# A change to a kernel

A Trainium2 kernel in raw Bass for eight cores. Each change is traced through the code before it is run; then its result is given, and at the end why.

## The reference

~~~python
import math
import jax, jax.numpy as jnp
from jax import lax
import numpy as np
D_MODEL = 1024
BATCH = 1
SEQ = 16384
DEPTH = 1
DEC_BATCH = 2
DEC_SEQ = 8192
PAST_LEN = 128
N_GROUPS = 3
WINDOWS = (128, 512, 2048)
DILATIONS = (1, 4, 16)
HEADS_PER_GROUP = 8
HEAD_DIM = 64
ATTN_WIDTH = HEADS_PER_GROUP * HEAD_DIM
QKV_WIDTH = N_GROUPS * ATTN_WIDTH
CONV_WIDTH = 512
CONV_K = 3
N_BRANCH = 2
IN_WIDTH = 3 * QKV_WIDTH + ATTN_WIDTH + 4 * CONV_WIDTH + N_BRANCH * D_MODEL
RMS_EPS = 1e-6
NEG_BIG = -1e30
kernel_name = "hybrid_dilated_attn_shortconv_encoder"
def _alibi_slopes():
    n = N_GROUPS * HEADS_PER_GROUP
    s = 2.0 ** (-8.0 * np.arange(1, n + 1) / n)
    return jnp.asarray(s.astype(np.float32).reshape(N_GROUPS, HEADS_PER_GROUP))
def _split_points():
    sizes = [QKV_WIDTH, QKV_WIDTH, QKV_WIDTH, ATTN_WIDTH,
             CONV_WIDTH, CONV_WIDTH, CONV_WIDTH, CONV_WIDTH, N_BRANCH * D_MODEL]
    return [int(v) for v in np.cumsum(sizes)[:-1]]
def _rmsnorm(x, g):
    xf = x.astype(jnp.float32)
    y = xf * lax.rsqrt(jnp.mean(xf * xf, axis=-1, keepdims=True) + RMS_EPS) * g.astype(jnp.float32)
    return y.astype(x.dtype)
def _dilated_band_attention(q, k, v, dil, radius, slopes):
    B, S, H, Dh = q.shape
    L = S // dil
    blk = radius
    nb = -(-L // blk)
    Lp = nb * blk
    def to_res(t):
        return t.reshape(B, L, dil, H, Dh).transpose(0, 2, 1, 3, 4)
    qr, kr, vr = to_res(q), to_res(k), to_res(v)
    qb = jnp.pad(qr, ((0, 0), (0, 0), (0, Lp - L), (0, 0), (0, 0))).reshape(B, dil, nb, blk, H, Dh)
    def key_windows(t):
        tp = jnp.pad(t, ((0, 0), (0, 0), (blk, blk + Lp - L), (0, 0), (0, 0)))
        tb = tp.reshape(B, dil, nb + 2, blk, H, Dh)
        return jnp.concatenate([tb[:, :, :-2], tb[:, :, 1:-1], tb[:, :, 2:]], axis=3)
    kw, vw = key_windows(kr), key_windows(vr)
    s = jnp.einsum('brnqhd,brnkhd->brhnqk', qb, kw,
                   preferred_element_type=jnp.float32) * (1.0 / math.sqrt(Dh))
    n_idx = jnp.arange(nb)[:, None, None]
    qpos = n_idx * blk + jnp.arange(blk)[None, :, None]
    kpos = (n_idx - 1) * blk + jnp.arange(3 * blk)[None, None, :]
    rel = jnp.abs(kpos - qpos)
    valid = (rel <= radius) & (kpos >= 0) & (kpos < L)
    dist = (rel * dil).astype(jnp.float32)
    bias = -slopes[:, None, None, None] * dist[None]
    s = jnp.where(valid, s + bias, NEG_BIG)
    m = jnp.max(s, axis=-1, keepdims=True)
    p = jnp.exp(s - m)
    den = jnp.sum(p, axis=-1)
    o = jnp.einsum('brhnqk,brnkhd->brnqhd', p, vw.astype(jnp.float32))
    o = o / jnp.transpose(den, (0, 1, 3, 4, 2))[..., None]
    lse = (m[..., 0] + jnp.log(den)).transpose(0, 1, 3, 4, 2)
    o = o.reshape(B, dil, Lp, H, Dh)[:, :, :L].transpose(0, 2, 1, 3, 4).reshape(B, S, H, Dh)
    lse = lse.reshape(B, dil, Lp, H)[:, :, :L].transpose(0, 2, 1, 3).reshape(B, S, H)
    return o, lse
def _layer(x, norm_g, w_in, b_gate, conv_w, w_attn_out, w_conv_out, w_o):
    B, S, _ = x.shape
    hn = _rmsnorm(x, norm_g)
    proj = jnp.einsum('bsd,de->bse', hn, w_in)
    q, k, v, z_a, hc, gb, gc, z_b, g = jnp.split(proj, _split_points(), axis=-1)
    shp = (B, S, N_GROUPS, HEADS_PER_GROUP, HEAD_DIM)
    q, k, v = q.reshape(shp), k.reshape(shp), v.reshape(shp)
    slopes = _alibi_slopes()
    outs, lses = [], []
    for gi in range(N_GROUPS):
        dil = DILATIONS[gi]
        radius = WINDOWS[gi] // (2 * dil)
        o, l = _dilated_band_attention(q[:, :, gi], k[:, :, gi], v[:, :, gi], dil, radius, slopes[gi])
        outs.append(o)
        lses.append(l)
    wts = jax.nn.softmax(jnp.stack(lses), axis=0)
    attn = jnp.einsum('gbsh,gbshd->bshd', wts, jnp.stack(outs))
    attn = attn.reshape(B, S, ATTN_WIDTH).astype(x.dtype)
    a = jnp.einsum('bsc,cd->bsd', jax.nn.silu(z_a) * attn, w_attn_out)
    u = gc * hc
    up = jnp.pad(u, ((0, 0), (1, 1), (0, 0)))
    conv = conv_w[0] * up[:, :-2] + conv_w[1] * up[:, 1:-1] + conv_w[2] * up[:, 2:]
    c = jnp.einsum('bsc,cd->bsd', jax.nn.silu(z_b) * (gb * conv), w_conv_out)
    gates = jax.nn.sigmoid(g + b_gate)
    g_a, g_c = jnp.split(gates, N_BRANCH, axis=-1)
    merged = g_a * a + g_c * c
    return x + jnp.einsum('bsd,de->bse', merged, w_o)
def setup_inputs(seed: int = 0) -> dict:
    key = jax.random.key(seed)
    ks = jax.random.split(key, 10)
    f32 = jnp.float32
    x_prompt = jax.random.normal(ks[0], (BATCH, SEQ, D_MODEL), f32)
    x_sample = jax.random.normal(ks[1], (DEC_BATCH, DEC_SEQ, D_MODEL), f32)
    norm_g = 1.0 + 0.02 * jax.random.normal(ks[2], (DEPTH, D_MODEL), f32)
    w_in = jax.random.normal(ks[3], (DEPTH, D_MODEL, IN_WIDTH), f32) * D_MODEL ** -0.5
    b_gate = 0.01 * jax.random.normal(ks[4], (DEPTH, N_BRANCH * D_MODEL), f32)
    conv_w = jax.random.normal(ks[5], (DEPTH, CONV_K, CONV_WIDTH), f32) * CONV_K ** -0.5
    w_attn_out = jax.random.normal(ks[6], (DEPTH, ATTN_WIDTH, D_MODEL), f32) * ATTN_WIDTH ** -0.5
    w_conv_out = jax.random.normal(ks[7], (DEPTH, CONV_WIDTH, D_MODEL), f32) * CONV_WIDTH ** -0.5
    w_o = jax.random.normal(ks[8], (DEPTH, D_MODEL, D_MODEL), f32) * D_MODEL ** -0.5
    final_g = 1.0 + 0.02 * jax.random.normal(ks[9], (D_MODEL,), f32)
    return {"x_prompt": x_prompt, "x_sample": x_sample, "norm_g": norm_g, "w_in": w_in,
            "b_gate": b_gate, "conv_w": conv_w, "w_attn_out": w_attn_out,
            "w_conv_out": w_conv_out, "w_o": w_o, "final_g": final_g}
def reference(x_prompt, x_sample, norm_g, w_in, b_gate, conv_w, w_attn_out, w_conv_out, w_o, final_g):
    hp, hs = x_prompt, x_sample
    for l in range(DEPTH):
        hp = _layer(hp, norm_g[l], w_in[l], b_gate[l], conv_w[l], w_attn_out[l], w_conv_out[l], w_o[l])
        hs = _layer(hs, norm_g[l], w_in[l], b_gate[l], conv_w[l], w_attn_out[l], w_conv_out[l], w_o[l])
    y_prompt = _rmsnorm(hp, final_g)
    y_sample = _rmsnorm(hs, final_g)
    return (y_prompt, y_sample)
~~~

## The kernel

This version passes the check below. Parts that the changes do not touch are left out, as marked.

~~~python
import contextlib
import heapq
import numpy as np
import ml_dtypes
import concourse.bass as bass
import concourse.mybir as mybir
from concourse.bass_utils import run_bass_kernel_spmd
F32 = mybir.dt.float32
BF16 = mybir.dt.bfloat16
AF = mybir.ActivationFunctionType
ALU = mybir.AluOpType
NCORES = 8
D = 1024
# ... lines 14 to 17 left out
WIN = 4096
# ... lines 19 to 21 left out
VB_T = 192
# ... lines 23 to 58 left out
class Ref:
    __slots__ = ("a", "cells", "n")
    def __init__(self, a, cells, n):
        self.a = a
        self.cells = cells
        self.n = n
class Buf:
# ... lines 66 to 70 left out
    def ap(self, col, dims, p0=0, npart=128):
        key = (col, tuple(map(tuple, dims)), p0, npart)
        if key not in self.memo:
            starts = np.array([col])
            for st, n in dims[:-1]:
                starts = (starts[:, None] + st * np.arange(n)[None, :]).ravel()
            st, n = dims[-1]
            if st == 1:
                lo = (self.byte0 + starts * self.isz) // self.cell
                hi = (self.byte0 + (starts + n) * self.isz - 1) // self.cell
                cells = {c for a, b in zip(lo.tolist(), hi.tolist()) for c in range(a, b + 1)}
            else:
                starts = (starts[:, None] + st * np.arange(n)[None, :]).ravel()
                cells = set(((self.byte0 + starts * self.isz) // self.cell).tolist())
            a = bass.AP(self.t, self.off + p0 * self.ps + col, [[self.ps, npart]] + [list(d) for d in dims])
            self.memo[key] = Ref(a, frozenset((self.space, c) for c in cells), int(np.prod([d[1] for d in dims])))
        return self.memo[key]
    def cols(self, c0, n, p0=0, npart=128):
        return self.ap(c0, [[1, n]], p0, npart)
# ... lines 90 to 93 left out
class Recorder:
# ... lines 95 to 99 left out
    def add(self, engs, fns, cost, reads, writes, dma=None):
        o = Op()
        o.i, o.fns, o.cost, o.dma = len(self.ops), fns, cost, dma
# ... lines 103 to 105 left out
        rc = set().union(*[r.cells for r in reads]) if reads else set()
        wc = set().union(*[w.cells for w in writes]) if writes else set()
        lastw, readers = self.lastw, self.readers
        for c in rc:
            w = lastw.get(c)
            if w is not None:
# ... lines 112 to 114 left out
        for c in wc:
            w = lastw.get(c)
            if w is not None:
                deps.add(w)
            deps.update(readers.get(c, ()))
        for c in rc:
            readers.setdefault(c, []).append(o.i)
# ... lines 122 to 125 left out
        self.ops.append(o)
        return o
    def schedule(self, window):
        ops = self.ops
        for o in ops:
            o.succ = []
        for o in ops:
            o.nd = len(o.deps)
            o.ready = 0.0
            for d in o.deps:
                ops[d].succ.append(o.i)
        names = ("pe", "act", "dve", "pool", "sp")
        free = dict.fromkeys(names, 0.0)
# ... lines 139 to 145 stand in the diff
                cand[n].append(o)
        for o in ops:
            if o.nd == 0:
                offer(o)
        while len(order) < len(ops):
            while done[low]:
                low += 1
            best = None
            for n in names:
                lim = low + window
                t0 = None
                for o in cand[n]:
                    if o.i <= lim:
                        t = max(free[n], o.ready)
                        if t0 is None or t < t0:
                            t0 = t
                if t0 is None:
                    continue
                pick = min((o for o in cand[n] if o.i <= lim and o.ready <= t0), key=lambda o: o.i)
                if best is None or (t0, pick.i) < best[:2]:
                    best = (t0, pick.i, n, pick)
            t0, _, n, o = best
            for m in o.engs:
                cand[m].remove(o)
            o.eng = n
            cost = o.cost[o.engs.index(n)] if isinstance(o.cost, tuple) else o.cost
            o.start = t0
# ... lines 173 to 181 stand in the diff
            order.append(o)
            for s in o.succ:
                q = ops[s]
                lat = 0.0 if o.dma is not None else LAT[n] if (q.engs != (n,) or n == "pe") else 0.06
                if n == "pe" and q.engs == ("pe",):
                    lat = 0.0
                q.ready = max(q.ready, o.end + lat)
                q.nd -= 1
# ... lines 190 to 192 left out
    def assign(self, order, n_sp, n_pool):
# ... lines 194 to 196 left out
        ring = {"sp": 0, "pool": 0}
        size = {"sp": n_sp, "pool": n_pool}
        known = {n: {} for n in ("pe", "act", "dve", "pool", "sp")}
        clock = {}
        last = {}
        for o in order:
            k = known[o.eng]
            need = []
            deps = [ops[d] for d in o.deps]
            if o.dma is not None:
                name = "d_%s%d" % (o.eng, ring[o.eng] % size[o.eng])
                ring[o.eng] += 1
                if name in last:
                    deps.append(last[name])
# ... lines 211 to 213 left out
            else:
                count[o.eng] += 1
# ... lines 216 to 235 left out
def build_program():
# ... lines 237 to 240 left out
    gvec = nc.dram_tensor("gvec", [D], F32, kind="ExternalInput")
# ... lines 242 to 249 left out
    with contextlib.ExitStack() as es:
# ... lines 251 to 253 left out
        hnT_t = sb("hnT", [128, 8 * WIN], BF16)
# ... lines 255 to 263 left out
        ps_t = es.enter_context(nc.psum_tensor("ps", [128, 4096], F32))
# ... lines 265 to 269 left out
        hnT = Buf("hnT", 128, 0, hnT_t[:], 2)
# ... lines 271 to 279 left out
        def yb(kb, nbytes, dt):
            lo = int(kb * 1024)
            assert lo % 32 == 0 and lo + nbytes <= YB, (kb, nbytes)
            a = Y_t[:, lo // 2:(lo + nbytes) // 2]
            if dt == F32:
                a = a.bitcast(F32)
            return Buf("Y", 128, lo, a, 4 if dt == F32 else 2)
        bankv = [Buf("ps", 2048, 2048 * b, ps_t[:, 512 * b:512 * (b + 1)], 4) for b in range(8)]
        bankb = [Buf("ps", 2048, 2048 * b, ps_t[:, 512 * b:512 * (b + 1)].bitcast(BF16), 2) for b in range(8)]
        bank2 = [Buf("ps", 2048, 2048 * b, ps_t[:, 512 * b:512 * (b + 2)], 4) for b in range(7)]
        gattn = yb(0, 16384, BF16)
        gconv = yb(16, 16384, BF16)
        ktV = [yb(32, 8192, BF16), yb(56, 8192, BF16)]
        qtV = [yb(40, 4096, BF16), yb(64, 4096, BF16)]
        vbV = [yb(44, 12288, BF16), yb(68, 12288, BF16)]
        vbF = [yb(44, 12288, F32), yb(68, 12288, F32)]
        accV = yb(80, 16384, F32)
        prV = [yb(96 + 4 * i, 4096, BF16) for i in range(2)]
        rscV = [yb(104 + 2 * i, 2048, F32) for i in range(2)]
        thV = [yb(108 + 2 * i, 2048, F32) for i in range(2)]
        thL = thV + [yb(116.5, 2048, F32), yb(54, 2048, F32)]
        vtV = yb(112, 5120, BF16)
        uV = yb(32, 8320, F32)
        gzV = yb(40.25, 8192, F32)
        hcsV = [yb(48.25 + 2 * i, 2048, F32) for i in range(2)]
        thbV = [yb(112 + 2 * i, 2048, F32) for i in range(2)]
        caV = yb(56, 8192, F32)
        conv_buf = [(uV, gzV, hcsV, thbV, caV),
                    (yb(56, 8320, F32), yb(64.5, 8192, F32), [yb(72.5 + 2 * i, 2048, F32) for i in range(2)],
                     [yb(76.5, 2048, F32), yb(117, 2048, F32)], yb(104, 8192, F32))]
        mergedV = yb(32, 32768, BF16)
        tgaV = [yb(64 + 4 * i, 2048, F32) for i in range(2)]
        tgcV = [yb(66 + 4 * i, 2048, F32) for i in range(2)]
        woV = yb(72, 16384, BF16)
        gb0 = yb(0, 4096, F32)
        xt0 = [yb(k, 4096, F32) for k in (4, 8, 12, 20)]
        xt0e = xt0 + [yb(k, 4096, F32) for k in (84, 88, 92)]
# ... lines 317 to 325 stand in the diff
        jk3 = yb(20, 2048, BF16)
        xt3 = [[yb(k, 4096, F32) for k in ks] for ks in ((104, 108, 0, 4, 8, 12, 16, 64, 68), (104, 0, 4, 8, 12, 24, 28))]
        def c_act(n):
            return 0.17 + n * 0.00084
        def c_dve(n):
            return 0.16 + n * 0.00107
        def c_dve2(n):
            return 0.15 + n * 0.00053
        def act(out, in_, func, scale=1.0, bias=None, accum=None):
            kw = {}
            rd, wr = [in_], [out]
            if bias is not None:
                kw["bias"] = bias.a
                rd.append(bias)
            if accum is not None:
                kw["accum_out"] = accum.a
                wr.append(accum)
            R.add("act", [lambda e: e.activation(out=out.a, in_=in_.a, func=func, scale=scale, **kw)],
                  c_act(in_.n) + (0.2 if accum is not None else 0), rd, wr)
        def tt(out, a, b, op, fast=False, eng="dve"):
            R.add(eng, [lambda e: e.tensor_tensor(out=out.a, in0=a.a, in1=b.a, op=op)],
                  c_dve2(out.n) if fast else c_dve(out.n), [a, b], [out])
        def stt(out, a, scalar, b, op0, op1, eng="dve"):
            rd = [a, b]
            sc = scalar
            if isinstance(scalar, Ref):
                rd.append(scalar)
                sc = scalar.a
            R.add(eng, [lambda e: e.scalar_tensor_tensor(out=out.a, in0=a.a, scalar=sc, in1=b.a, op0=op0, op1=op1)],
                  c_dve(out.n), rd, [out])
        def ts(eng, out, a, s1, s2, op0, op1=None, cost=None):
            rd = [a]
            sc1 = s1
            if isinstance(s1, Ref):
# ... lines 360 to 364 left out
        def copy(out, in_, engs=("act", "dve"), dcost=None):
            if isinstance(engs, str):
                engs = (engs,)
            costs = tuple(c_act(in_.n) if n == "act" else (dcost or c_dve(in_.n)) for n in engs)
            o = R.add(engs, None, costs, [in_], [out])
            def fn(e):
                if o.eng == "act":
                    return e.activation(out=out.a, in_=in_.a, func=AF.Copy)
                return e.tensor_copy(out=out.a, in_=in_.a)
            o.fns = [fn]
# ... lines 375 to 400 left out
        def transposes(pairs, writes):
            rd = {id(i): i for _, i in pairs}
            fns = [(lambda e, o=o, i=i: e.transpose(out=o.a, in_=i.a, identity=ident.a)) for o, i in pairs]
            R.add("pe", fns, 0.0575 * len(pairs), list(rd.values()) + [ident], writes)
        def dma(q, out, in_, reads, writes, us, kind="d"):
            return R.add(q, [lambda e: e.dma_start(out=out, in_=in_)], 0.45 if q == "sp" else 0.6, reads, writes, (kind, us))
        def dma_tr(out, in_, us):
            R.add("sp", [lambda e: e.dma_start_transpose(out=out.a, in_=in_.a)], 1.3, [in_], [out], ("t", us))
        def dram_ref(name, i):
            return Ref(None, frozenset([(name, i)]), 0)
        def runs(h, i0, n):
            out = []
            while n:
# ... lines 414 to 418 left out
                else:
                    out.append([pos, ln])
                i0 += ln
                n -= ln
            return out
        def own0(h):
            return 64 + 128 * h
        def own_rhs(h, kt, c):
            b = kt * WIN + 1024 * c
# ... lines 428 to 434 stand in the diff
        def conv_group(h, ct):
            return 1 if (h, ct) == (0, 0) else 24 * h + 12 + ct
        seq = [None] * 48
        for h in range(NHALF):
            for u, (hp, g) in enumerate(UNITS):
                grp = [c + g * 512 + hp * 128 for c in (C_Q, C_K, C_V)]
                if u % 3 == 1 and hp > 0:
                    grp.append(C_ZA + (hp - 1) * 128)
                if u == 11:
                    grp.append(C_ZA + 3 * 128)
                seq[unit_group(h, u)] = grp
            for ct in range(4):
                seq[conv_group(h, ct)] = [c + ct * 128 for c in (C_HC, C_GC, C_GB, C_ZB)]
            for dt_ in range(8):
                seq[24 * h + 16 + dt_] = [C_G + dt_ * 128, C_G + 1024 + dt_ * 128, INW + dt_ * 128]
        wst = {"i": 0}
        PLACE = {2: (1, 0, 3)}
        def wload(k, js=range(4), after=(), behind=None):
            if k >= len(seq):
                return
            assert wst["i"] - 1 <= k <= wst["i"]
            wst["i"] = k + 1
            for j in js:
                if j >= len(seq[k]):
                    continue
                col = seq[k][j]
                s = wslot(k, j)
                src = bass.AP(wblk, (col // 128) * 128 * 1024, [[1024, 128], [1, 1024]])
                o = wbf.cols(s * 1024, 1024)
                d = dma("pool", o.a, src, list(after), [o], 1.7)
                if behind is not None:
                    d.deps.add(behind.i)
        def wslot(k, j):
            assert wst["i"] > k
            return 4 * (k % 2) + PLACE.get(k, range(4))[j]
        def w_lhsT(s, kt):
            return wbf.cols(s * 1024 + kt * 128, 128)
        ring = {"r": tuple(range(8)), "i": 0, "at": dict.fromkeys(range(8), 0)}
# ... lines 473 to 476 left out
        def next_bank(among=None):
            return use_bank(min(among or ring["r"], key=lambda b: (ring["at"][b], b)))
# ... lines 479 to 484 left out
        def proj_own(bk, s, h, c, by_block=False):
            if by_block:
                for j in range(4):
                    proj(bk, s, [(lambda kt: hnT.cols(kt * WIN + (4 * c + j) * 256 + 64, 128),
# ... lines 489 to 492 left out
        def stat_pair(np_=128):
            c0 = 2 * (R_stat["i"] % 16)
            R_stat["i"] += 1
            return stat.cols(c0, 1, 0, np_), stat.cols(c0 + 1, 1, 0, np_)
        def root(ms, rs, np_=128):
            mh = cf.cols(CF_MH, 1, 0, np_)
            R.add("pool", [lambda e: e.tensor_tensor(out=rs.a, in0=ms.a, in1=mh.a, op=ALU.pow)], 0.65, [ms, mh], [rs])
            return rs
        def rms_stat(src, junk, np_=128):
            ms, rs = stat_pair(np_)
            act(junk, src, AF.Square, scale=1.0 / 32, accum=ms)
            ts("pool", ms, ms, EPS, None, ALU.add, cost=0.25)
            return root(ms, rs, np_)
# ... lines 506 to 510 left out
        def ln_tile(loads, dsts, xts, xns, gb, junk, bank, after=(), kind="late"):
            xt, xn = oldest(xts), oldest(xns)
            x_all, n_all = xt.cols(0, 1024), xn.cols(0, 1024)
            parts = [dram_ref("part%d" % xt.byte0, k) for k in range(len(loads))]
            for k, (row0, dims, p0, np_) in enumerate(loads):
                o = xt.cols(0, 1024, p0, np_)
                d = dma("sp", o.a, bass.AP(xw, row0 * D, [[st * D, n] for st, n in dims] + [[1, D]]), list(after),
                        [o if k == 0 else parts[k]], 1.7 * np_ / 128, kind)
                if k == 0:
                    first, waits = d, d.deps
                else:
# ... lines 522 to 527 stand in the diff
                    dma_tr(buf.ap(col, [[step, 8], [1, n]]), xn.cols(0, 1024, p0, n), 0.01 * n)
                return first
            pb = bankb[bank]
            transposes([(pb.cols(kt * 128, 128), xn.cols(kt * 128, 128)) for kt in range(8)], [pb.cols(0, 1024)])
            for hcol, hd, pcol, pd in dsts:
                copy(hnT.ap(hcol, [[WIN, 8]] + hd), pb.ap(pcol, [[128, 8]] + pd))
            return first
        def load_vec(v, buf):
            o = buf.cols(0, 1024)
            dma("sp", o.a, bass.AP(v, 0, [[0, 128], [1, D]]), [], [o], 1.7)
        def ln_own(p, bank):
            return ln_tile([(16 * 64 + R16[p], [(16, 128)], 0, 128)], [(p * 256 + 64, [[1, 128]], 0, [[1, 128]])],
                    xt0e, xn0, gb0, jk0, bank, kind="d")
        def ln_span(c, i0s, n, bank):
            loads = [(16 * i0 + c, [(16, n), (4, 4)], 4 * n * k, 4 * n) for k, i0 in enumerate(i0s)]
            dsts = [(1024 * c + i0, [[256, 4], [1, n]], 4 * n * k, [[1, 4], [4, n]]) for k, i0 in enumerate(i0s)]
            ln_tile(loads, dsts, xt0, xn0, gb0, jk0, bank)
        def ln_beside():
            (pa, _), (pb, _) = runs(0, own0(0) + 128, 1) + runs(0, own0(0) - 1, 1)
            copy(ex.ap(0, [[3, 8], [1, 2]]), hnT.ap(pa, [[WIN, 8], [15 * 256 + pb - pa, 2]]), "dve", dcost=0.2)
            xt, xn = oldest(xt0), oldest(xn0)
            x1, n1 = xt.cols(0, 1024, 0, 1), xn.cols(0, 1024, 0, 1)
            dma("sp", x1.a, bass.AP(xw, 16 * (own0(1) + 128) * D, [[D, 1], [1, D]]), [], [x1], 0.1)
            rs = rms_stat(x1, jk0.cols(0, 1024, 0, 1), 1)
            stt(n1, x1, rs, gb0.cols(0, 1024, 0, 1), ALU.mult, ALU.mult)
            pb_ = bankb[ln_bank()]
            one1 = cbf.cols(384, 1, 0, 1)
            R.add("pe", [(lambda e, kt=kt: e.transpose(out=pb_.cols(2 * kt, 1).a, in_=xn.cols(128 * kt, 128, 0, 1).a,
                                                       identity=one1.a)) for kt in range(8)],
                  0.45, [n1, one1], [pb_.cols(0, 1024)])
            copy(ex.ap(2, [[3, 8]]), pb_.ap(0, [[2, 8]]), "dve", dcost=0.2)
# ... lines 559 to 574 left out
        def carry(h, g, hp, par):
# ... lines 576 to 579 left out
            t0, kdims = tile_dims(g, h == 1, 128)
            _, vdims = tile_dims(g, h == 1, VB_T)
# ... lines 582 to 588 left out
        def pieces(h, g, hp, par, k, by_block=(), vt=vtV):
# ... lines 590 to 594 left out
            def setup():
# ... lines 596 to 598 left out
                t0 = {0: h, 1: h, 2: 16 * h}[g]
# ... lines 600 to 618 left out
            def tr(t0s, cols):
                def f():
                    bk = next_bank()
                    pb = bankb[bk]
# ... lines 623 to 736 left out
        def flat(h, u, k):
            hp, g = UNITS[u]
# ... lines 739 to 741 left out
        def group(g, par, es_, c, first):
# ... lines 743 to 768 left out
            def values(phase):
                mms = []
                for wide in (True, False):
                    for x in range(4):
                        _, lo, hi = tiles(x)
                        for rt in range(2):
                            hh = rt ^ phase
                            t = (1 - rt) if wide else rt
                            c0 = 0 if wide else 64 * rt
                            n = 128 if wide else 64
                            first = wide and x == 0 and phase == 0
# ... lines 780 to 801 left out
        def step(grp):
# ... lines 803 to 812 left out
            if grp is not None:
                grp[1]()
        finc = {"i": 0}
        def fin_gate(h, sza, cc, th):
            bk = next_bank()
            bv = bankv[bk].cols(0, 512)
            proj_own(bk, sza, h, cc)
            act(th, bv, AF.Tanh, scale=0.5)
            stt(th, th, 1.0, bv, ALU.add, ALU.mult)
        def fin_rest(hp, cc, th):
            rsc = rscV[finc["i"] % 2]
            finc["i"] += 1
            ca, cb = cc * 512, NOWN + cc * 512
            copy(rsc.cols(0, 512, 0, 64), accV.cols(ca, 512, 64, 64), "act")
            copy(rsc.cols(0, 512, 64, 64), accV.cols(cb, 512, 0, 64), "act")
# ... lines 828 to 830 left out
            for p0, c0 in ((0, ca), (64, cb)):
                r = rsc.cols(0, 512, p0, 64)
                tt(r, accV.cols(c0, 512, p0, 64), r, ALU.mult)
            stt(gattn.cols(hp * NOWN + cc * 512, 512), rsc.cols(0, 512), 0.5, th, ALU.mult, ALU.mult)
        def fin_both(h, hp, sza, cc):
            th = thV[cc % 2].cols(0, 512)
            fin_gate(h, sza, cc, th)
            fin_rest(hp, cc, th)
        def load_et(i, after=()):
            o = etv.cols((i % 2) * 1536, 1536)
            dma("sp", o.a, bass.AP(et_d, (i % 4) * 128 * 1536, [[1536, 128], [1, 1536]]), list(after), [o], 1.25)
        def masks(h):
            if h == 0:
                ts("dve", patt.cols(0, 192), cbf.cols(0, 192), cf.cols(CF_FL, 1), 1.0, ALU.mult, ALU.add)
# ... lines 845 to 851 stand in the diff
                R.tag = "att%d.%d" % (h, u)
                if gi == 1:
                    if h * 4 + hp + 1 < 8:
                        load_et(h * 4 + hp + 1, [hnT.cols(15 * 256 + 64, 128)] if h + hp == 0 else ())
                k2 = unit_group(h, u + 2)
                if u < 11:
                    wload(k2)
                    nxt = flat(h, u + 1, unit_group(h, u + 1))
# ... lines 860 to 865 stand in the diff
                    if u == 11 and c == 3:
                        for cc in range(4):
                            fin_gate(h, wslot(unit_group(h, 11), 3), cc, thL[cc].cols(0, 512))
# ... lines 869 to 883 stand in the diff
        def conv_chunk(h, ct, cc, buf=conv_buf[0], by_block=False):
            CH = [[128, 4], [1, 128]]
            u_, gz, hcs_, thb_, _ = buf
            k = cvc["i"] % 2
            cvc["i"] += 1
            hcs, thb = hcs_[k].cols(0, 512), thb_[k].cols(0, 512)
            bs = [next_bank() for _ in range(4)]
            for b_, j in zip(bs, (0, 1, 3, 2)):
                proj_own(b_, wslot(conv_group(h, ct), j), h, cc, by_block)
            b_hc, b_gc, b_zb, b_gb = (bankv[b_].cols(0, 512) for b_ in bs)
            act(hcs, b_hc, AF.Copy)
            tt(u_.ap(4 * cc * 130 + 1, [[130, 4], [1, 128]]), bankv[bs[1]].ap(0, CH),
               hcs_[k].ap(0, CH), ALU.mult)
            act(thb, b_zb, AF.Tanh, scale=0.5)
            stt(thb, thb, 1.0, b_zb, ALU.add, ALU.mult)
            tt(gz.cols(cc * 512, 512), b_gb, thb, ALU.mult)
        def conv_end(h, ct, buf=conv_buf[0]):
            u_, gz, hcs_, _, ca = buf
            cw = [cf.cols(CF_CW + ct * 3 + k, 1) for k in range(3)]
            beside = u_.ap(129, [[15 * 130 - 129, 2]])
            if h == 0:
                k = cvc["i"] % 2
                cvc["i"] += 1
                b1, b2 = next_bank(), next_bank()
                s_hc, s_gc = (wslot(conv_group(h, ct), j) for j in range(2))
# ... lines 909 to 913 left out
                tt(beside, bankv[b2].cols(0, 2), hcs_[k].cols(0, 2), ALU.mult)
                tt(ue.cols(2 * ct, 1), bankv[b2].cols(2, 1), hcs_[k].cols(2, 1), ALU.mult)
                copy(ue.cols(2 * ct + 1, 1), u_.cols(15 * 130 + 128, 1), "dve", dcost=0.2)
            else:
                copy(beside, ue.cols(2 * ct, 2), "dve", dcost=0.2)
            U = lambda r0, nr, c0: u_.ap(r0 * 130 + c0, [[130, nr], [1, 128]])
            A = lambda r0, nr: ca.ap(r0 * 128, [[128, nr], [1, 128]])
            ts("dve", A(0, 16), U(0, 16, 1), cw[1], None, ALU.mult, cost=1.29)
            for dst, src, n, c0, w in ((4, 0, 12, 1, 0), (1, 12, 3, 1, 0), (0, 15, 1, 0, 0),
                                       (0, 4, 12, 1, 2), (12, 1, 3, 1, 2), (15, 0, 1, 2, 2)):
                stt(A(dst, n), U(src, n, c0), cw[w], A(dst, n), ALU.mult, ALU.add)
            stt(gconv.cols(ct * NOWN, NOWN), ca.cols(0, NOWN), 0.5, gz.cols(0, NOWN), ALU.mult, ALU.mult)
        def conv(h):
            w = FIRST_CONV[h]
# ... lines 928 to 933 stand in the diff
                        conv_chunk(h, ct, cc)
                        if ct - w in (1, 2) and cc % 2:
                            i = 2 * (ct - w - 1) + cc // 2
                            fin_rest(3, i, thL[i].cols(0, 512))
                conv_end(h, ct)
        mgc = {"i": 0}
        def merge(h):
            base = 24 * h + 16
            ring["r"] = tuple(range(8))
            for dt_ in range(8):
# ... lines 944 to 953 stand in the diff
                if dt_ in (5, 6):
                    for j in range(4):
                        d_ = 4 * (dt_ - 5) + j
                        o = woV.cols(d_ * 1024, 1024)
                        dma("pool", o.a, bass.AP(wblk, (80 + d_) * 128 * 1024, [[1024, 128], [1, 1024]]), [], [o], 1.7)
                for cc in range(4):
                    k = mgc["i"] % 2
                    mgc["i"] += 1
                    tga, tgc = tgaV[k].cols(0, 512), tgcV[k].cols(0, 512)
                    bs = [next_bank() for _ in range(4)]
                    proj_own(bs[0], s_ga, h, cc)
                    proj_own(bs[1], s_gc, h, cc)
                    for j, gv in enumerate((gattn, gconv)):
                        o = bankv[bs[2 + j]].cols(0, 512)
                        pe([(o, wbf.cols(s_o * 1024 + (4 * j + ct) * 128, 128), gv.cols(ct * NOWN + cc * 512, 512),
                             ct == 0, ct == 3, 128) for ct in range(4)], [o])
                    b_a, b_c, o_a, o_c = (bankv[b_].cols(0, 512) for b_ in bs)
                    act(tga, b_a, AF.Tanh, scale=0.5, bias=cf.cols(CF_HB + dt_, 1))
                    act(tgc, b_c, AF.Tanh, scale=0.5, bias=cf.cols(CF_HB + 8 + dt_, 1))
                    stt(tga, tga, 1.0, o_a, ALU.add, ALU.mult)
                    stt(tgc, tgc, 1.0, o_c, ALU.add, ALU.mult)
                    tt(mergedV.cols(cc * 4096 + dt_ * 512, 512), tga, tgc, ALU.add)
        def sqrt_recip(ms, rs, bias):
            R.add("act", [lambda e: e.activation(out=ms.a, in_=ms.a, func=AF.Sqrt, bias=bias.a)], 0.3, [ms, bias], [ms])
            R.add("dve", [lambda e: e.reciprocal(out=rs.a, in_=ms.a)], 0.1, [ms], [rs])
            return rs
        eps = cf.cols(CF_EPS, 1)
        def out_load(h, p):
            xb = xt3[h][p % len(xt3[h])]
            row0 = 16 * own0(h) + R16[p]
            xt = xb.cols(0, 1024)
            dma("sp", xt.a, bass.AP(xw, row0 * D, [[16 * D, 128], [1, D]]), [], [xt], 1.7)
# ... lines 986 to 989 left out
        def out_tile(h, p, b0):
            xb, row0 = out_load(h, p)
            xt = xb.cols(0, 1024)
# ... lines 993 to 995 left out
            ms, rs = stat_pair()
# ... lines 997 to 1003 left out
        def out_last(p, banks, waiting):
            xb, row0 = out_load(1, p)
            part = []
            for (c0, n), b in zip(((0, 512), (512, 256), (768, 256)), banks):
                o, xh = bankv[b].cols(0, n), xb.cols(c0, n)
                out_product(o, p, c0, n)
                ms, rs = stat_pair()
                stt(xh, o, 0.5, xh, ALU.mult, ALU.add)
                act(jk3.cols(0, n), xh, AF.Square, scale=1.0 / 32, accum=ms)
                part.append((ms, rs))
                if c0 == 0:
                    waiting[0]()
            (m0, r0), (m1, _), (m2, rs) = part
# ... lines 1017 to 1019 left out
            sqrt_recip(m2, rs, r0)
            for nh in range(2):
                xh = xb.cols(512 * nh, 512)
                stt(xh, xh, rs, fgV[1].cols(512 * nh, 512), ALU.mult, ALU.mult)
                dma("sp", bass.AP(y_d, (row0 - 1024) * D + 512 * nh, [[16 * D, 128], [1, 512]]), xh.a, [xh],
                    [dram_ref("y", row0 + nh * TOK_CORE)], 0.9)
        R.tag = "start"
        ring["r"] = (0, 1, 4, 5, 6, 7)
        grow, one = yb(96, 4096, F32), yb(100, 512, F32)
        g_in, ones = grow.cols(0, 1024, 0, 1), one.cols(0, 128, 0, 1)
        idle = yb(100.5, 1024, BF16)
        R.add("dve", [lambda e: e.memset(ones.a, 1.0)], 0.1, [], [ones])
        R.add("dve", [lambda e: e.memset(idle.cols(0, 512).a, 0.0)], 0.2, [], [idle.cols(0, 512)])
        def warm(n, after=()):
            o, w, x = bankv[5].cols(0, 512), idle.cols(0, 128), idle.cols(0, 512)
            R.add("pe", [lambda e: e.matmul(o.a, lhsT=w.a, rhs=x.a, start=True, stop=True)] * n, 0.43 * n,
                  [w, x] + list(after), [o])
        bcount = {"i": 0}
# ... lines 1038 to 1044 stand in the diff
        dma("sp", ident.a, bass.AP(cbf_d, 384, [[512, 128], [1, 128]]), [], [ident], 0.1)
# ... lines 1046 to 1078 stand in the diff
            if c == 0:
                for f in (lambda: ts("dve", cf.cols(CF_HB, 16), cf.cols(CF_BG, 16), 0.5, None, ALU.mult, cost=0.2),
                          lambda: masks(0), lambda: masks(1)):
                    f()
                    R.ops[-1].deps.add(xload[4].i)
                setup()
        R.tag = "start4"
        ln_beside()
        load_et(0, [hnT.cols(15 * 256 + 64, 128)])
        conv_end(0, 0, conv_buf[1])
# ... lines 1089 to 1103 stand in the diff
            if h == 0:
                ring["r"] = (0, 1, 4, 5)
                wload(24 + 1)
                s0, _, nxt = pieces(1, 0, 0, 0, 24, vt=vtV2)
                for c in range(4):
                    seg_in(c)
                nxt = nxt[:4] + nxt[6:14] + nxt[4:6] + nxt[14:]
                for p in range(16):
                    R.tag = "out%d.%d" % (h, p)
                    late.append(out_tile(h, p, (2, 6)[p % 2]))
                    if p:
                        late.pop(0)()
                    if p == 12:
                        s0()
                    if p >= 4:
                        nxt.pop(0)()
                late.pop(0)()
                while nxt:
                    nxt.pop(0)()
            else:
                load_vec(fgvec, fgV[1])
                for p in range(15):
                    late.append(out_tile(h, p, 2 * (p % 4)))
                    if 0 < p < 14:
                        late.pop(0)()
                out_last(15, (6, 7, 0), late)
# ... lines 1130 to 1133 left out
        sp_tail = [o for o in order if o.eng == "sp"][-3:]
# ... lines 1135 to 1143 left out
        with nc.Block() as block:
            def make(kind):
                def body(e):
                    for o in order:
# ... lines 1148 to 1164 left out
                        elif o.token[1] in rank[kind]:
                            ins.then_inc(sem[kind], 1)
# ... lines 1167 to 1173 left out
            for kind, name in (("sp", "sync"), ("act", "scalar"), ("dve", "vector"), ("pe", "tensor"), ("pool", "gpsimd")):
# ... lines 1175 to 1186 left out
def kernel(x_prompt, x_sample, norm_g, w_in, b_gate, conv_w, w_attn_out, w_conv_out, w_o, final_g):
# ... lines 1188 to 1202 left out
    gvec = np.ascontiguousarray(np.asarray(norm_g, np.float32)[0])
# ... lines 1204 to 1208 left out
    for (sid, t0, S) in lay:
# ... lines 1210 to 1227 left out
~~~

## The check

Each version is built for the chip and then run in the instruction-level simulator with its race detector on. The run must end, and the outputs must be finite and agree with the reference within bounds. A version can fail by a data race, a semaphore race, a deadlock, NaN or inf, wrong values, a read of memory that it has not written, or a refusal by the build. The simulator fills memory that was never written with NaN and refuses most reads of bytes that still belong to an earlier tile. The race detector takes semaphore waits and drains, with what follows from them, as order. Queue order serves between TensorE's matmuls and transposes, except in the row-tile case below; on another engine it does not order a compute instruction's write after an earlier compute instruction's read, whatever the distance. It also counts as data races, when nothing orders them, two engines on one PSUM bank and 32-partition quadrant, reads included; two matmuls from different row tiles of one tiling mode into one bank and quadrant; and two Pool instructions in which different Q7 cores both read or both write the same 16 partitions, the cores being counted from each operand's start partition. A wait on an engine's compute instruction covers its earlier compute instructions. Most reads of SBUF or PSUM bytes last written under another tensor's name are refused, padding included.

## Change 1, to the kernel above

~~~diff
--- before.py
+++ after.py
@@ -139,7 +139,7 @@
         cand = {n: [] for n in names}
         done = [False] * len(ops)
         low = 0
-        dma_free = {"sp": 0.0, "pool": 0.0}
+        dma_free = {"sp": 5.3, "pool": 5.3}
         order = []
         def offer(o):
             for n in o.engs:
@@ -173,9 +173,16 @@
             free[n] = t0 + cost
             if o.dma is not None:
                 begin = max(t0 + cost, dma_free[n])
-                both = max(0.0, dma_free["pool" if n == "sp" else "sp"] - begin) / 2
-                dma_free[n] = begin + o.dma[1] + min(both, o.dma[1])
-                o.end = dma_free[n] + 2.6 + (2.5 if o.dma[0] == "late" else 0.0)
+                if n == "pool" and 5 < t0 < 28:
+                    begin = max(t0 + cost + 3.7, dma_free[n])
+                us = o.dma[1] * (1.0 if begin > 42 else 1.15 if begin < 7 or begin > 30 else 1.9 if n == "pool" else 1.75)
+                both = max(0.0, dma_free["pool" if n == "sp" else "sp"] - begin) / 2 if begin > 42 else 0.0
+                done_at = begin + us + min(both, us)
+                if o.dma[1] > 0.1:
+                    dma_free[n] = done_at
+                else:
+                    done_at = t0 + cost + 0.1
+                o.end = done_at + 2.6 + (2.5 if o.dma[0] == "late" else 0.0)
             else:
                 o.end = t0 + cost
             done[o.i] = True
@@ -317,9 +324,9 @@
         xn0 = [yb(24 + 2 * i, 2048, BF16) for i in (0, 1, 3)]
         jk0 = yb(28, 2048, BF16)
         segV = yb(88, 16384, BF16)
-        gb1 = yb(104, 4096, F32)
-        xt1 = [yb(k, 4096, F32) for k in (108, 112, 72, 76, 80)]
-        xn1 = [yb(84 + 2 * i, 2048, BF16) for i in range(2)]
+        gb1 = yb(108, 4096, F32)
+        xt1 = [yb(k, 4096, F32) for k in (72, 76, 104, 112)]
+        xn1 = [yb(80 + 2 * i, 2048, BF16) for i in range(4)]
         jk1 = yb(116, 2048, BF16)
         fgV = [yb(112, 4096, F32), yb(16, 4096, F32)]
         vtV2 = yb(22, 5120, BF16)
@@ -428,7 +435,7 @@
             if h == 0:
                 return hnT.ap(b + 64, [[256, 4], [1, 128]])
             return hnT.ap(b + 192, [[256, 4], [-192, 2], [1, 64]])
-        UNITS = [(0, 0), (0, 1), (0, 2)] + [(hp, g) for hp in (1, 2, 3) for g in (2, 1, 0)]
+        UNITS = [(0, 0), (0, 1), (0, 2)] + [(hp, g) for hp in (1, 2, 3) for g in (2, 0, 1)]
         FIRST_CONV = (1, 0)
         def unit_group(h, u):
             return 24 * h + u + (h == 0 and u > 0)
@@ -522,6 +529,15 @@
                     d.deps |= waits
             x_all = Ref(x_all.a, x_all.cells.union(*[q.cells for q in parts]), x_all.n)
             rs = rms_stat(x_all, junk.cols(0, 1024))
+            if kind == "d" and bank is None:
+                for half, (b, eng) in enumerate(((2, "dve"), (3, "dve"))):
+                    c0 = 512 * half
+                    pb = bankb[b]
+                    stt(xn.cols(c0, 512), Ref(xt.cols(c0, 512).a, x_all.cells, 512), rs, gb.cols(c0, 512), ALU.mult, ALU.mult)
+                    transposes([(pb.cols(j * 128, 128), xn.cols(c0 + j * 128, 128)) for j in range(4)], [pb.cols(0, 1024)])
+                    for hcol, hd, pcol, pd in dsts:
+                        copy(hnT.ap(4 * half * WIN + hcol, [[WIN, 4]] + hd), pb.ap(pcol, [[128, 4]] + pd), eng)
+                return first
             stt(n_all, x_all, rs, gb.cols(0, 1024), ALU.mult, ALU.mult)
             if bank is None:
                 for buf, col, step, p0, n in dsts:
@@ -845,7 +861,7 @@
             else:
                 ts("dve", patt.cols(192, 192), cbf.cols(192, 192), cf.cols(CF_FL + 3, 1), 1.0, ALU.mult, ALU.add)
         def attention(h, more=()):
-            fin = []
+            fin = {}
             for u in range(12):
                 hp, g = UNITS[u]
                 gi = u % 3
@@ -860,6 +876,9 @@
                 else:
                     nxt = [lambda cc=cc: conv_chunk(h, FIRST_CONV[h], cc) for cc in range(4)]
                 per = (len(nxt) + 3) // 4
+                if gi == 2 and u < 11:
+                    for cc, uc in enumerate(((u, 1), (u, 3), (u + 1, 1), (u + 1, 3))):
+                        fin[uc] = lambda cc=cc, hp=hp, k=k2: fin_both(h, hp, wslot(k, 3), cc)
                 for c in range(4):
                     if u == 11 and c == 1:
                         wload(k2, (0, 1, 2))
@@ -869,15 +888,13 @@
                     step(group(g, u % 2, (h * 4 + hp) % 2, c, gi == 0))
                     if (u, c) in more:
                         more[u, c]()
-                    if gi == 0 and fin:
-                        fin.pop(0)()
+                    if (u, c) in fin:
+                        fin[u, c]()
                     for _ in range(per):
                         if nxt:
                             nxt.pop(0)()
                 while nxt:
                     nxt.pop(0)()
-                if gi == 2 and u < 11:
-                    fin = [(lambda cc=cc, hp=hp, k=k2: fin_both(h, hp, wslot(k, 3), cc)) for cc in range(4)]
             wload(k2, (3,))
             step(None)
         cvc = {"i": 0}
@@ -928,6 +945,8 @@
             ring["r"] = tuple(range(8))
             for ct in range(w, 4):
                 R.tag = "conv%d.%d" % (h, ct)
+                if (h, ct) == (0, 3):
+                    load_vec(gvec, gb1)
                 if ct > w:
                     wload(conv_group(h, ct) + 1)
                     for cc in range(4):
@@ -944,10 +963,8 @@
                 R.tag = "merge%d.%d" % (h, dt_)
                 s_ga, s_gc, s_o = (wslot(base + dt_, j) for j in range(3))
                 wload(base + dt_ + 1)
-                if h == 0 and dt_ == 0:
-                    load_vec(gvec, gb1)
                 if h == 0 and dt_ < 5:
-                    for t in range((0, 4, 7, 10, 13)[dt_], (4, 7, 10, 13, 16)[dt_]):
+                    for t in range((0, 2, 6, 10, 13)[dt_], (2, 6, 10, 13, 16)[dt_]):
                         ln_h1(4 + t % 2, t // 2, [mergedV.cols(3 * 4096 + (dt_ - 1) * 512, 512)] if dt_ else ())
                 if h == 0 and dt_ == 5:
                     load_vec(fgvec, fgV[0])
@@ -1038,7 +1055,7 @@
         def ln_bank():
             bcount["i"] += 1
             return 2 + bcount["i"] % 2
-        wload(0, (2,))
+        wload(0, (2, 1))
         R.add("dve", [lambda e: e.memset(cf.cols(CF_MH, 1).a, -0.5)], 0.1, [], [cf.cols(CF_MH, 1)])
         R.add("dve", [lambda e: e.memset(cf.cols(CF_EPS, 1).a, EPS)], 0.1, [], [cf.cols(CF_EPS, 1)])
         dma("sp", g_in.a, bass.AP(gvec, 0, [[D, 1], [1, D]]), [], [g_in], 0.1)
@@ -1046,33 +1063,32 @@
         f_in, pat_in = cf.cols(CF_CW, 32), cbf.cols(0, 384)
         dma("pool", f_in.a, cfp_d.ap(), [], [f_in], 0.2)
         dma("pool", pat_in.a, bass.AP(cbf_d, 0, [[512, 128], [1, 384]]), [], [pat_in], 0.3)
-        for _ in range(2):
-            warm(2)
+        warm(4)
         for j in range(2):
             b = bankv[6 + j].cols(0, 512)
             pe([(b, ones, grow.cols(512 * j, 512, 0, 1), True, True, 128)], [b])
             copy(gb0.cols(512 * j, 512), b, "act")
-        for _ in range(4):
+        for _ in range(13):
             warm(2)
-        xload = [ln_own(0, ln_bank())]
-        warm(2, [xn0[0].cols(0, 1024)])
-        wload(0, (1,), behind=xload[0])
-        xload.append(ln_own(1, ln_bank()))
-        warm(2, [xn0[1].cols(0, 1024)])
-        wload(0, (0,), behind=xload[1])
-        for p in (2, 3):
-            xload.append(ln_own(p, ln_bank()))
-            wload(1, (p - 2,), behind=xload[p])
+        xload = [ln_own(0, None)]
+        wload(0, (0,), behind=xload[0])
+        for p in (1, 2, 3):
+            xload.append(ln_own(p, None))
+            wload(1, ((0, 1, 3)[p - 1],), behind=xload[p])
         setup, chunks, rest = pieces(0, 0, 0, 0, 0, by_block=(0, 1))
         for c in range(4):
             R.tag = "start%d" % c
+            ring["r"] = (0, 1, 4, 6, 7) if c == 0 else (0, 1, 4, 5, 6, 7)
             for f in chunks[c]:
                 f()
+            if c == 0:
+                for p in (0, 0, 0, 1, 1):
+                    warm(2, [hnT.cols(7 * WIN + p * 256 + 64, 128)])
             for j in range(4):
                 if c < 3:
                     xload.append(ln_own(4 * c + 4 + j, ln_bank()))
-                    if c == 0 and j < 2:
-                        wload(1, (3 - j,), behind=xload[4 + j])
+                    if c == 0 and j == 0:
+                        wload(1, (2,), behind=xload[4])
                 else:
                     ln_span(j, (48, 192), 16, ln_bank())
             conv_chunk(0, 0, c, conv_buf[1], c < 2)
@@ -1089,15 +1105,17 @@
         for f in rest:
             f()
         wload(2, after=[hnT.cols(12 * 256 + 64, 128)])
-        def halo(c):
+        def halo(*cs):
             def f():
-                for i0s, n in (((0,), 32), ((32, 208), 16), ((224,), 32)):
-                    ln_span(c, i0s, n, next_bank())
+                for c in cs:
+                    for i0s, n in (((0,), 32), ((32, 208), 16), ((224,), 32)):
+                        ln_span(c, i0s, n, next_bank())
             return f
+        halos = {(0, 3): halo(0), (1, 0): halo(1), (1, 1): halo(2), (1, 2): halo(3)}
         late = []
         for h in range(NHALF):
             ring["r"] = (0, 1, 6, 7)
-            attention(h, {uc: halo(c) for c, uc in enumerate(((0, 3), (1, 0), (1, 1), (1, 2)))} if h == 0 else ())
+            attention(h, halos if h == 0 else ())
             conv(h)
             merge(h)
             R.tag = "out%d" % h
~~~

### Trace

1. Hunks in order.
 - `schedule`: the DMA time estimate changes (`dma_free` starts at 5.3, plus `us` and `done_at`). No buffer is touched.
 - `gb1` moves to 108, `xt1` to 72, 76, 104, 112, `xn1` to 80 through 86.
 - `UNITS` takes order 2, 0, 1 for hp 1 to 3.
 - `ln_tile` gains a two-half path through banks 2 and 3.
 - `attention`: `fin` becomes a dict keyed by (u, c).
 - `conv`/`merge`: the `gb1` load moves to conv (0,3), and the `ln_h1` tiles are redistributed.
 - Start: `wload` order, `warm` counts and ring; `ln_own` with bank None for p 0..3; `warm` after `chunks[0]`.
 - `halo` becomes variadic with the same four keys.

2. Scheduler. Can a changed estimate break an order? `order` still takes only offered operations. The first go in at `o.nd == 0`, and later ones are counted down by `q.nd -= 1`, so any order produced is topological over `deps`. The lowest undone operation has all its predecessors done and lies within `low + window`, so `best` is never None. `behind.i` names an earlier operation. DMA slots add `deps.append(last[name])`, the earlier DMA in that same order. Times choose among legal orders only. The wait emission in `assign` is left out, but its printed part takes tokens from `order`, not from times. No cycle arises.

3. Weights at the start. `wload(0,(2,1))`: `wst["i"]` is 0, then 1. `wload(0,(0,))` satisfies 0 <= 0 <= 1. For p=1,2,3, `wload(1,...)` loads j = 0, 1, 3; the first call has k=1 and `i`=1, leaving 2. At c=0, j=0, `wload(1,(2,))` is recorded with `xload[4]`, which has just been appended (0..3 precede it). Group 0 has j 0,1,2 all loaded. Group 1 has 0,1,3,2 all loaded before `conv_chunk(0,0,0,...)` is recorded. Nothing unwritten is read.

4. New `ln_tile` branch. Does another caller enter it with differently shaped `dsts`? The condition is `kind == "d" and bank is None`. `ln_own` passes `kind="d"`; `ln_span` uses the default "late". `ln_h1`'s body is left out, so its kind cannot be read. The other None-bank path unpacks five fields.
 First trip, p=0, half 0: `stt` writes `xn` columns 0..511 from PSUM-free SBUF inputs. Four transposes write bank 2 bf16 columns 0..511. The DVE copy reads `[[128,4],[1,128]]` and writes hnT at kt 0..3, column 64.
 Half 1: c0=512, bank 3, hnT at `4*WIN + 64`, kt 4..7. For p=3 the base is 832. Together the eight kt rows are filled.
 `eng` is a string, which `copy` wraps in a tuple, and TensorE to PSUM then DVE to SBUF is legal. The declared write covers the whole bank, and a bank is one 2048-byte cell, so DVE read and next transpose are ordered through deps. The Trainium skill's PSUM page says packed transposes in one bank are fine because nothing accumulates; here there are four.

5. `warm` after `chunks[0]`. It writes bank 5 and reads `idle` at 100.5..101.5. Could bank 5 hold a live projection? `ring["r"] = (0, 1, 4, 6, 7) if c == 0` keeps 5 away from `next_bank` during c=0. `conv_chunk` wants four distinct banks out of five, and `next_bank` picks the least recent. From c=1 bank 5 returns, and `R.add` with `[o]` orders the write after write. Does `idle` survive? Start buffers are xt0e up to 96, grow and one up to 100.5, conv_buf[1] at 56..78.5, 104..112 and 117..119, and vtV at 112..117. None reaches 100.5; `prV` belongs to attention. The extra reads of hnT (kt 7, p 0 and 1) were written by `ln_own`.

6. Moved Y buffers, lifetimes. `gb1` is 108..112, which is also `thV` and so `thL[0]`, `thL[1]`. The load is recorded at the top of conv (0,3). With w=1, the `fin_rest` calls give i = 0, 1 at ct=2 and i = 2, 3 at ct=3. The latter use `thL[2]` (116.5) and `thL[3]` (54). So both lower buffers have had their last read, and the recorder orders the DMA after it. During ct=3, conv_buf[0] writes 32..52.25, 56..64 and 112..116; `fin_rest` writes 104..108. None lands in 108..112.
 In merge, xt1 (72..80, 104..108, 112..116), xn1 (80..88) and jk1 (116..118) are disjoint from segV 88..104, mergedV 32..64 and tga/tgc 64..72. woV at 72..88 loads from dt_ 5, after the last `ln_h1` at dt_ 4, and fgV[0] at 112 likewise. accV 80..96 is dead by then: `fin_rest(3,...)` ended in conv. The tile ranges 0-2, 2-6, 6-10, 10-13, 13-16 cover all 16.

7. `UNITS` and the gate weights. `seq` adds `C_ZA + (hp-1)*128` at u % 3 == 1. For u=2, `k2 = unit_group(h,4)`: for h=0 that is 5, hp=1, so the fourth entry is ZA of hp 0, in slot 7. `wload(k2)` at u=2 precedes `fin` at (2,1). During u=3 the load is group 6, in slots 0..3, so slot 7 stays. u=5 takes unit 7 (hp 2, ZA of hp 1) and u=8 takes unit 10 (hp 3, ZA of hp 2). u=11 keeps its own.

8. Is accV complete when `fin` reads it, and not yet overwritten? `step` is partly left out, so its depth must come from evidence. The old code ran cc=0 after step (u+1,0) with g=0 last, whose windows run over neighbouring tokens, while columns are ordered by residue. That read needed chunk 3 of unit u retired, giving a lag of one step. `step(None)` once at the end agrees.
 New trips: at (2,1), chunk 0 is retired and cc=0 is read. At (2,3), chunks 0..2 are retired and cc=1 is read. At (3,1), unit 2 is complete and cc=2 is read; unit 3 has overwritten only chunk 0. At (3,3), cc=3 is read while unit 3 has retired chunks 0..2, so columns 1536.. are intact.
 The middle trip, u=5, has g=1 last.

9. That needs g=1 chunk c to cover exactly columns 512c onward. hnT position 1024c + 256k holds residue c+4k (`ln_span` reads rows `16*i0 + c` with step 4). Four such blocks form residue c modulo 4, which is dilation 4's own chunk. Unit 2 has g=2, four residues of 16, also 512 columns. g=0 is the spread one and now never stands last. Position 0, 1, 2 in hp 0 also ends local. The mapping inside `group` is left out, but the layout supports it.

10. Early gattn writes. `fin_rest` for hp 0 writes bytes 0..4 KiB, which is gb0. The last gb0 reader is the halo at (1,2), and the first `fin` is (2,1). hp 1 writes 4..8 KiB, xt0's place, later still. `th`/`rsc` at 104..112 are clear of prV 96..104 and vtV 112..117.

11. Parity change: (hp,0) and (hp,1) swap buffers. ktV, qtV and vbV have equal sizes on both sides. Unit 11 stays on parity 1, so conv_buf[0] and thL[3] at 54 reuse only parity 0. `carry` takes g and par explicitly, and `setup` has them from `pieces`; their bodies are left out.

12. Weighing. No printed line gives a failure. The riskiest new access is `fin` at (u,1) reading accV columns 0..511 while its unit still runs; the one-step lag and the g=1-last `UNITS` close it. The residual doubt lies in unseen `group`, `carry` and `ln_h1`. The forecast is a pass.

Verdict before the run: it passes the check (chance of passing: 86 in 100).

### Result

The version passed the check. It also gave the right result on a Trainium2 chip.

## Why change 1 passed

A near version gave wrong values:

~~~text
output 0 (1, 16384, 1024): relative error 1.594e-01 (under 2e-2 is asked for); farthest at (0, 7674, 254): -4.170343399047852 for -0.6497842669487
output 1 (2, 8192, 1024): relative error 1.599e-01 (under 2e-2 is asked for); farthest at (1, 7486, 871): 1.7257452011108398 for -1.5078771114349365
~~~

From that version to this one (the hunks that bear on the fault; 7 others are left out):

~~~diff
--- before.py
+++ after.py
@@ -318,6 +325,6 @@
         jk0 = yb(28, 2048, BF16)
         segV = yb(88, 16384, BF16)
-        gb1 = yb(104, 4096, F32)
-        xt1 = [yb(k, 4096, F32) for k in (108, 112, 72, 76)]
+        gb1 = yb(108, 4096, F32)
+        xt1 = [yb(k, 4096, F32) for k in (72, 76, 104, 112)]
         xn1 = [yb(80 + 2 * i, 2048, BF16) for i in range(4)]
         jk1 = yb(116, 2048, BF16)
~~~

The change could most easily have broken at the gain vector for the second half. `load_vec(gvec, gb1)` now runs at the top of conv (0,3), while `fin_rest` still has work there: with w = 1, the condition `ct - w in (1, 2)` gives i = 2 and 3 at ct = 3. Each of those calls copies `accV` into `rscV` (104..106 or 106..108 KiB). The line `gb1 = yb(108, 4096, F32)` keeps the vector clear of them. Its bytes 108..112 are `thL[0]` and `thL[1]`, last read at ct = 2.

The near version kept `gb1 = yb(104, 4096, F32)`; the hunk shown changes only the buffers, so the early load is taken to stand in both versions. The two late calls therefore overwrote the loaded vector, and `ln_h1` in merge scaled by what `fin_rest` had left in `rscV`, attention scratch instead of the gain. The recorder ordered the writes, so no race arose; the values were finite and wrong, near 1.6e-1 in both outputs, which fits one of two halves being damaged. The message names no buffer, so the link is drawn from the code.

In the kernel before the change `gb1` also stood at 104, protected because the load came at `dt_ == 0` of merge, after the last `fin_rest`. The deciding rule is from the code: a recorded order protects against races, not against reuse before the last reader.

The trace in hindsight. The forecast was right. Step 6 decided it: it ran i = 0, 1 at ct = 2 and i = 2, 3 at ct = 3, noted that `fin_rest` writes 104..108, and found nothing landing in 108..112. One statement in step 11 is false: `conv_buf[0]` does not reuse only parity 0, since its `caV = yb(56, 8192, F32)` lies on `ktV[1]`, which is parity 1. It does no harm, because `conv_chunk` never touches that buffer and `conv_end` writes it only after `attention` has ended. The other steps hold against the printed code. Step 12 ranked the `accV` read as riskiest, though the near run points to the `gb1` move. Steps 8 and 9 rested on the left-out parts of `step` for the lag and of `group` for the column map; step 2 on unseen waits in `assign`; steps 4 and 11 left `ln_h1`, `carry` and `setup` open. The pass settles these for this version in the simulator, and the chip run gave the right result.

To carry over. When a load is moved earlier in a kernel that reuses scratch by byte range, list every write between its new place and its last reader that touches those bytes; recorded dependencies order such an overwrite but do not prevent it.
